# A change to a kernel

A Trainium2 kernel in raw Bass. Each change is traced through the code before it is run; then its result is given, and at the end why.

## The inputs

From the reference program:

~~~python
D_MODEL = 1024
BATCH = 1
SEQ = 1024
DEPTH = 1
DEC_BATCH = 8
DEC_SEQ = 16
PAST_LEN = 512
CHUNK = 64
QUERY_BLOCK = CHUNK
N_HEADS = 8
HEAD_DIM = 64
ATT_WIDTH = N_HEADS * HEAD_DIM
N_IDX_HEADS = 8
IDX_DIM = 64
MAX_TOPK = 256
D_RNN = D_MODEL
N_RNN_BLOCKS = 8
RNN_BLOCK = D_RNN // N_RNN_BLOCKS
CONV_WIDTH = 4
LRU_C = 8.0
N_GROUPS = 4
EXPERTS_PER_GROUP = 4
N_EXPERTS = N_GROUPS * EXPERTS_PER_GROUP
TOP_K_EXPERTS = 2
D_EXPERT = 256
ROPE_THETA = 10000.0
LN_EPS = 1e-5
DN_ALPHA = (2.0 * DEPTH) ** 0.25
DN_BETA = (8.0 * DEPTH) ** -0.25
SPLITS = (ATT_WIDTH, ATT_WIDTH, ATT_WIDTH, N_IDX_HEADS * IDX_DIM, IDX_DIM, N_IDX_HEADS,
          D_RNN, D_RNN, D_MODEL, D_MODEL)
D_IN_PROJ = int(sum(SPLITS))
SPLIT_POINTS = tuple(int(v) for v in np.cumsum(SPLITS)[:-1])
kernel_name = 'hybrid_dsa_rglru_hmoe_stream'
~~~

## The kernel

This version passes the check below. Parts that the changes do not touch are left out, as marked.

~~~python
import numpy as np
import concourse.bass as bass
from concourse import mybir
D = 1024
KB = D // 128
PROMPT, BATCH_S, SEQ_S, PAST = 1024, 8, 16, 512
TP = PROMPT // 128
TOK = PROMPT + BATCH_S * SEQ_S
TT = TOK // 128
H, HD = 8, 64
CHUNK = 64
LS = PAST + SEQ_S
# ... lines 13 to 15 left out
E, DE = 16, 256
MS = 192
MR = MS // 2
MT_MAX = TOK // MS
ALPHA = 2.0 ** 0.25
EPS = 1e-5
# ... lines 22 to 35 left out
def host_constants():
# ... lines 37 to 47 left out
    eps = np.full((128, 1), EPS, np.float32)
# ... lines 49 to 54 left out
def build(nc, I, O):
    f32, f32r, bf16, i32 = mybir.dt.float32, mybir.dt.float32r, mybir.dt.bfloat16, mybir.dt.int32
    ALU, ACT, AX = mybir.AluOpType, mybir.ActivationFunctionType, mybir.AxisListType
    def sb(name, shape, at, dt=f32):
        return nc.alloc_sbuf_tensor_at(name, shape, dt, offset=at)
# ... lines 60 to 66 left out
    A0 = 16512
# ... lines 68 to 76 left out
    MISC = small("misc", [128, 128 + 128 + 8 + 20 + 1 + 1 + 1])
# ... lines 78 to 81 left out
    VEC = small("channel_vectors", [128, KB, NV])
    HB = small("half_gate_biases", [128, KB, 2])
# ... lines 84 to 90 left out
    MX = small("row_max", [128, 8 * H + BATCH_S])
    NMX = small("minus_row_max", [128, 8 * H + BATCH_S])
    SUMS = small("row_sum", [128, 8 * H + BATCH_S])
    RSUM = small("inverse_row_sum", [128, 8 * H + BATCH_S])
    RTT = small("rope_tmp", [128, 256])
# ... lines 96 to 99 left out
    PRIO = MISC[:, 264:284]
    XHo = A1
    XLo = XHo + 36864
    R2 = XLo + 36864
# ... lines 104 to 122 left out
    SC = sb("scores", [128, o + LK], R5)
# ... lines 124 to 128 left out
    Z = sb("z", [128, 2, 256], R6 + 40960)
# ... lines 130 to 140 left out
    RKT = sb("rope_tmp_index_key", [128, 2, 64], b + 17408)
# ... lines 142 to 190 left out
    DP = D
    YACC = sb("y", [128, TT, DP], XLo)
# ... lines 193 to 199 left out
    LNP = sb("ln_params", [128, 4, D], M2)
    C0 = M2 + 16384
# ... lines 202 to 206 left out
    HOT_TOKEN = sb("token_by_expert", [128, 2, TT, 2, E], C0 + 2240 + 6 * 576, bf16)
# ... lines 208 to 215 left out
    G1 = sb("g1", [128, 12, TT], C0 + 6848)
    BEFORE = sb("earlier_tokens", [128, 128], A0)
    ONES = sb("ones", [128, 128], A0 + 512)
    ST = sb("ln_stats", [128, TT, 54], A0 + 1024)
    POSF = sb("position_in_expert", [128, 2, TT], A0 + 2976)
    GATES = sb("gates", [128, 2, TT], A0 + 3072)
    TILE0 = sb("first_token_of_tile", [128, TT], A0 + 3168)
    NMAXF = sb("largest_expert_f32", [128, 1], A0 + 3296)
    NMAX = sb("largest_expert", [128, 1], A0 + 3328, i32)
    GIDX = sb("row_source", [MR, 2, E], A0 + 3360, i32)
    ROWT = sb("row_token", [MR, 2, E], A0 + 3488, i32)
    ROWG = sb("row_gate", [MR, 2, E], A0 + 3616)
    ROWU = sb("row_unused", [MR, 2, E], A0 + 3744)
    ROWF = sb("row_token_f32", [MR, 2, E], C0 + 7616)
# ... lines 230 to 233 left out
    TTAB = sb("row_tables", [MR, 2, 2, E], A0 + 4256)
# ... lines 235 to 241 left out
    WOR = [sb(f"w_out_raw_{i}", [128, KB, WC], a) for i, a in enumerate((XLo + 7 * 4096, M3 + 32768))]
    assert M3 + 32768 + 8192 <= END
    XG = sb("expert_rows", [MR, 2, 2, DP], R2)
    XGT = sb("expert_rows_T", [128, 2, KB, 2, MS], R2 + 16384, f32r)
    XGTF = sb("expert_rows_T_whole", [128, KB, MS], R2 + 16384)
    YE = sb("expert_out", [MR, 2, 2, D], R2 + 40960)
    HE = sb("expert_hidden", [128, 2, 2, MS], R2 + 57344)
    SE = sb("expert_silu", [128, 2, 2, MS], R2 + 60416)
    assert R2 + 60416 + 3072 <= M2 + 2 * 4 * D
    WGH = sb("w_gate_up_hi", [128, KB, 2 * DE], XLo, f32r)
    WGL = sb("w_gate_up_lo", [128, KB, 2 * DE], XLo + 16384, f32r)
# ... lines 253 to 259 stand in the diff
    HEH = sb("expert_hidden_hi", [128, 2, MS], XHo + 32768, f32r)
    HEL = sb("expert_hidden_lo", [128, 2, MS], XHo + 34304, f32r)
    X1D = nc.dram_tensor("x1_by_token", (1 + TOK, D), f32, kind="Internal").ap()
    YSUM = nc.dram_tensor("x1_and_experts_by_token", (1 + TOK + 2 * MR, D), f32, kind="Internal").ap()
    FILLS = [YSUM[1 + TOK:1 + TOK + MR, :].rearrange("p (a b) -> p a b", b=256)]
    FILLS += [YSUM[1 + TOK + MR:, :].rearrange("p (a b) -> p a b", b=256)]
    FILLS += [X1D[0:1, :].rearrange("p (a b) -> p a b", b=256)]
    WG_D = I["w_gate_up"].rearrange("e (k p) n -> e p k n", p=128)
    WD_D = I["w_down"].rearrange("e (k p) n -> e p k n", p=128)
    PS = nc.alloc_psum_tensor("psum", [128, 8, 512], f32)
    s_block_stored = sem("block_stored")
    s_act_own = sem("act_own")
    s_attn_hi = sem("attn_hi")
# ... lines 273 to 285 left out
    s_dve_own = sem("dve_own")
# ... lines 287 to 305 left out
    s_y_stored = sem("y_stored")
# ... lines 307 to 324 left out
    s_rows_known = sem("rows_known")
# ... lines 326 to 336 left out
    s_std_ready = sem("std_ready")
# ... lines 338 to 362 left out
    s_y_ready = sem("y_ready")
# ... lines 364 to 378 left out
    s_down_lo = sem("down_lo")
# ... lines 380 to 382 left out
    s_expert_rows_loaded = [sem(f"expert_rows_loaded_{i}") for i in range(2)]
    s_expert_rows_turned = sem("expert_rows_turned")
    s_expert_rows_stored = sem("expert_rows_stored")
    s_gate_up_hi = sem("gate_up_hi")
    s_gate_up_lo = [sem(f"gate_up_lo_{m}") for m in range(4)]
# ... lines 388 to 394 left out
    s_expert_out = sem("expert_out")
    s_expert_out_kept = [sem(f"expert_out_kept_{i}") for i in range(2)]
    s_sums_loaded = [sem(f"sums_loaded_{i}") for i in range(4)]
    s_sums_begun = sem("sums_begun")
    s_mean_ready = sem("mean_ready")
# ... lines 400 to 500 left out
    def route(dve, v, link):
        def bc(x, n):
            return x.unsqueeze(2).broadcast_to([128, TT, n])
        def first_max(x, mx, tmp, tm, hot, prio, n):
            link(v.tensor_reduce(mx, x, AX.X, ALU.max))
            link(v.tensor_tensor(tmp, x, bc(mx, n), ALU.is_equal))
            link(v.tensor_tensor(tmp, tmp, prio.unsqueeze(1).broadcast_to([128, TT, n]), ALU.mult))
            link(v.tensor_reduce(tm, tmp, AX.X, ALU.max))
            link(v.tensor_tensor(hot, tmp, bc(tm, n), ALU.is_equal))
        lg, le = LG[:, :, 0:4], LG[:, :, 4:20].rearrange("p t (q i) -> p t q i", q=4)
        lm, tmp, hot = G16[:, 0, :, :], G16[:, 1, :, :], G16[:, 2:4, :, :]
        def over_experts(x):
            return x.unsqueeze(3).broadcast_to([128, 2, TT, E])
        first_max(lg, G1[:, 0, :], G4[:, 3, :, :], G1[:, 1, :], G4[:, 0, :, :], PRIO[:, 16:20], 4)
        v.tensor_tensor(G4[:, 1, :, :], lg, bc(G1[:, 0, :], 4), ALU.subtract).then_inc(s_route_steps, 1)
        link(v.tensor_scalar(G4[:, 3, :, :], G4[:, 0, :, :], 1.0, BIG, ALU.subtract, ALU.mult))
        link(v.tensor_tensor(lm.rearrange("p t (q i) -> p t q i", q=4), le,
# ... lines 518 to 530 stand in the diff
        link(v.tensor_tensor(G16[:, 0:2, :, :], hot, pos, ALU.mult))
        link(v.tensor_reduce(POSF[:, :, :], G16[:, 0:2, :, :], AX.X, ALU.add))
        mark_slots(v)
# ... lines 534 to 540 stand in the diff
        dve.wait_ge(s_act_once, GROUP_EXP)
        link(v.tensor_reduce(G1[:, 2, :], G4[:, 2, :, :], AX.X, ALU.add))
        link(v.reciprocal(G1[:, 3, :], G1[:, 2, :]))
        dve.wait_ge(s_act_once, PAIR_EXP)
        link(v.tensor_scalar(G1[:, 9, :], G1[:, 5, :], 1.0, ALPHA, ALU.add, ALU.mult))
        link(v.reciprocal(G1[:, 9, :], G1[:, 9, :]))
        link(v.tensor_tensor(GATES[:, 0, :], G1[:, 9, :], G1[:, 3, :], ALU.mult))
        link(v.tensor_tensor(GATES[:, 1, :], GATES[:, 0, :], G1[:, 5, :], ALU.mult))
        rest = GATES
        for i in range(3):
            link(v.tensor_copy(GATE_PART[:, i, :, :], rest[:, :, :]))
            if i < 2:
                link(v.tensor_tensor(GATE_REST[:, i, :, :], rest[:, :, :], GATE_PART[:, i, :, :], ALU.subtract))
                rest = GATE_REST[:, i, :, :]
        for i in range(3):
            last = v.tensor_tensor(HOT_GATE[:, :, :, i, :], hot, over_experts(GATE_PART[:, i, :, :]), ALU.mult)
        last.then_inc(s_at_slot, 1)
        v.tensor_copy(NMAX[:, :], NMAXF[:, :]).then_inc(s_rows_known, 1)
    def keep_row_gates(dve, v):
        dve.wait_ge(s_route_products, 3)
# ... lines 561 to 566 stand in the diff
        eng.wait_ge(s_gate_up_hi, 4 * e + m + 1)
        g.tensor_tensor(WGL[:, :, slice_of(m)], WG[e % 2][:, :, slice_of(m)], WGH[:, :, slice_of(m)].bitcast(f32),
                        ALU.subtract).then_inc(s_gate_up_lo[m], 1)
    def mark_slots(v):
# ... lines 571 to 575 left out
    with nc.Block() as block:
        @block.sync
        def _(sp):
            sp.dma_start(MISC[:, :], I["c_misc"]).then_inc(s_misc, 16)
            rows = [("conv_w", 4), ("conv_b", 1), ("b_rg_a", 1), ("b_rg_x", 1),
# ... lines 581 to 599 left out
            sp.dma_start(RBIAS[:, 0:4], I["b_router_group"].broadcast_to([128, 4])).then_inc(s_const, 16)
            sp.dma_start(RBIAS[:, 4:20], I["b_router_expert"].broadcast_to([128, 16])).then_inc(s_const, 16)
# ... lines 602 to 708 left out
            for t in range(TT - 3, TT):
                sp.wait_ge(s_w_out_lo, 2)
                sp.dma_start(YACC[:, t, 0:D], x_rows(t)).then_inc(s_xres[1], 16)
# ... lines 712 to 718 left out
            for j, name in enumerate(("ln1_g", "ln1_b", "ln2_g", "ln2_b")):
                sp.dma_start(LNP[:, j, :], I[name].broadcast_to([128, D])).then_inc(s_lnp, 16)
# ... lines 721 to 724 left out
            for name, r0, n in (("new_conv_prompt", 0, 3), ("new_conv_sample", 3, 24), ("new_h_prompt", 27, 1),
                                ("new_h_sample", 28, 8)):
                sp.dma_start(O[name], OUTR[r0:r0 + n, :]).then_inc(s_states_stored, 16)
            def begin_sums(t):
                sp.wait_ge(s_x1, t + 1)
                sp.dma_start(X1D[1 + 128 * t:1 + 128 * t + 128, :], YACC[:, t, 0:D]).then_inc(s_x1_kept, 16)
                sp.dma_start(YSUM[1 + 128 * t:1 + 128 * t + 128, :], YACC[:, t, 0:D]).then_inc(s_sums_begun, 16)
# ... lines 732 to 740 left out
            def expert_dma(i, par):
                e = 2 * i + par
                if not isinstance(e, int) or e + 2 < E:
                    for m in range(4):
                        sp.wait_ge(s_gate_up_lo[m], e + 1)
                    sp.dma_start(WG[par][:, :, :], of(WG_D, e + 2)).then_inc(s_gate_up_loaded[par], 16)
                    sp.wait_ge(s_down_lo, e + 1)
# ... lines 748 to 751 left out
                expert_dma(i, 0)
                expert_dma(i, 1)
            for i in (E // 2 - 2, E // 2 - 1):
# ... lines 755 to 763 stand in the diff
                        sp.wait_ge(s_ost, tile * 32)
# ... lines 765 to 778 stand in the diff
        @block.gpsimd
        def _(pool):
            g = nc.gpsimd
            step = [0]
            def link(ins):
                step[0] += 1
                ins.then_inc(s_pool_own, 1)
                pool.wait_ge(s_pool_own, step[0])
            def low_chunk(c, half):
# ... lines 788 to 790 left out
                g.tensor_tensor(WL[:, c % 2, ks, 0:w], WRAW[:, half, :, 0:w],
                                WH[:, c % 2, ks, 0:w].bitcast(f32), ALU.subtract).then_inc(s_chunk_lo, 1)
            g.memset(WQ[:, :, :], 0.0).then_inc(s_zero, 1)
            for c, (name, c0, w) in enumerate(CHUNKS):
                nh = 4
                for t in range(TT):
# ... lines 797 to 812 left out
                    tmp = RTT[:, 0:64 * nh].rearrange("p (h d) -> p h d", h=nh)
# ... lines 814 to 818 left out
                    g.tensor_tensor(r, r, tmp, ALU.add).then_inc(s_roped, 1)
            def split_piece(p_):
# ... lines 821 to 824 left out
                g.tensor_tensor(RLO[:, p_ % 2, :, :], RRAW[:, p_ % 2, :, :],
                                RHI[:, p_ % 2, :, :].bitcast(f32), ALU.subtract).then_inc(s_piece_split, 1)
# ... lines 827 to 831 left out
            pool.wait_ge(s_attn_lo, TP)
# ... lines 833 to 837 left out
            for c in range(1, NWC):
                for q in range(2):
                    ks = slice(4 * q, 4 * q + 4)
                    pool.wait_ge(s_w_out_hi, 2 * c + q + 1)
                    g.tensor_tensor(WOL[:, c % 2, ks, :], WOR[1][:, ks, :], WOH[:, c % 2, ks, :].bitcast(f32),
                                    ALU.subtract).then_inc(s_w_out_lo, 1)
            def gather_rows(par, column, done):
# ... lines 845 to 850 stand in the diff
            pool.wait_ge(s_fill, 16 * len(FILLS))
            pool.wait_ge(s_x1_kept, 16 * TT)
# ... lines 853 to 858 stand in the diff
            pool.wait_ge(s_rows_known, 2)
            pool.wait_ge(s_sums_begun, 16 * TT)
            for e in range(E):
                if e + 3 < E:
                    pool.wait_ge(s_expert_rows_turned, 4 * e + 8)
                    gather_rows(1 - e % 2, e + 3, s_expert_rows_loaded[1 - e % 2])
# ... lines 865 to 875 stand in the diff
                    pool.wait_ge(s_ox, 82 * j + 5 * e + 7)
                    gather_rows(0, 0, s_expert_rows_loaded[0])
                    pool.wait_ge(s_ov, tile * 5 + 5)
# ... lines 879 to 881 left out
        def _(pe):
# ... lines 883 to 1110 left out
            for i in range(BATCH_S + 2):
# ... lines 1112 to 1123 left out
                if 0 <= i - 1 < BATCH_S:
# ... lines 1125 to 1133 left out
                    for hp in range(4):
                        rows = slice(32 * hp, 32 * hp + 32)
# ... lines 1136 to 1138 left out
                if 0 <= i - 2 < BATCH_S:
# ... lines 1140 to 1145 left out
                    for k in range(5):
                        for hp in range(4):
                            rows, cols = slice(32 * hp, 32 * hp + 32), slice(128 * hp, 128 * hp + 128)
# ... lines 1149 to 1171 left out
            def router(t):
# ... lines 1173 to 1177 left out
                for k in range(KB):
                    rows = slice(32 * (k % 4), 32 * (k % 4) + 32)
# ... lines 1180 to 1273 left out
            def down_products(e, j):
                if j == 0:
                    if isinstance(e, int) and e == 0:
                        pe.wait_ge(s_rows_known, 4)
                    pe.wait_ge(s_down_lo, e + 1)
                    pe.wait_ge(s_hidden_lo, e + 1)
                wait(pe, s_expert_out, 4 * e + j - 1)
                h, nn = divmod(j, 2)
                rows, cols = slice(MR * h, MR * h + MR), slice(512 * nn, 512 * nn + 512)
# ... lines 1283 to 1297 left out
            pe.wait_ge(s_expert_out, 4 * E)
            pe.wait_ge(s_rows_known, 3)
            with pe.If(overflowing(pe)):
                with pe.Fori(0, MT_MAX - 1) as j_:
                    pe.wait_ge(s_at_slot, j_ * 6 + 13)
                    row_table(HOT_TOKEN, 2, 0, None)
                    row_table(HOT_GATE, 2, 2 * E, None).then_inc(s_route_products, 1)
# ... lines 1305 to 1311 stand in the diff
                                    c = MS * k + MR * h
                                    last = tr(PS[:, 4 + s, c:c + MR],
                                              XG[:, 0, h, 128 * (2 * s + k):128 * (2 * s + k) + 128], IDENT[0:MR, 0:MR])
# ... lines 1315 to 1320 left out
                        for j in range(4):
                            h, nn = divmod(j, 2)
# ... lines 1323 to 1327 left out
        def _(act):
            a_ = nc.scalar.activation
            step = [0]
            def link(ins):
                step[0] += 1
                ins.then_inc(s_act_own, 1)
                act.wait_ge(s_act_own, step[0])
            def mark(ins):
                step[0] += 1
                ins.then_inc(s_act_own, 1)
                return step[0]
            def high_chunk(c, half):
# ... lines 1340 to 1345 left out
                a_(WH[:, c % 2, ks, 0:w], WRAW[:, half, :, 0:w], ACT.Copy).then_inc(s_chunk_hi, 1)
            def high_x(t):
                for hf in range(2):
                    i = 2 * t + hf
                    act.wait_ge(s_x_transposed, i + 1)
                    a_(XH[:, 4 * hf:4 * hf + 4, 128 * t:128 * t + 128],
                       PS[:, 4 + i % 4, :].rearrange("p (k n) -> p k n", k=4), ACT.Copy).then_inc(s_x_hi, 1)
# ... lines 1353 to 1359 left out
            def store_turned(gi):
# ... lines 1361 to 1370 left out
                if t < TP or name != "qi":
# ... lines 1372 to 1374 left out
                    a_(dst[:, hp0:hp0 + 2, ts], ps[:, 0:256].rearrange("p (k n) -> p k n", k=2), ACT.Copy,
                       scale=-(HD ** -0.5) if name == "q" and t < TP else 1.0).then_inc(s_z_T_stored, 1)
# ... lines 1377 to 1396 left out
            def sample_index_step(i):
# ... lines 1398 to 1403 left out
                if 1 <= i <= BATCH_S:
# ... lines 1405 to 1407 left out
                    a_(RLD[:, b_ % 2, :], PS[:, 6:8, :].rearrange("p a b -> p (a b)")[:, 0:LK], ACT.Relu,
                       scale=HD ** -0.5).then_inc(s_smp_relu, 1)
# ... lines 1410 to 1460 left out
            for j in range(NPAIR + 3):
# ... lines 1462 to 1467 left out
                for a in (2 * j, 2 * j + 1) if j < NPAIR else ():
                    n = 128 * (ATT_ORDER[a // H] + 1)
                    act.wait_ge(s_max_done, a + 1)
                    a_(P[:, a % 3, 0:n], P[:, a % 3, 0:n], ACT.Exp, bias=MX[:, a:a + 1], scale=-1.0,
                       accum_out=SUMS[:, a:a + 1]).then_inc(s_exp_done, 1)
# ... lines 1473 to 1482 left out
            for i in range(BATCH_S + 3):
# ... lines 1484 to 1504 left out
                if 0 <= i - 1 < BATCH_S:
# ... lines 1506 to 1510 left out
                    a_(PD[:, b_ % 2, :], PS[:, 0:2, :].rearrange("p a b -> p (a b)")[:, 0:LK], ACT.Exp,
                       bias=NMX[:, a:a + 1], scale=HD ** -0.5, accum_out=SUMS[:, a:a + 1]).then_inc(s_smp_exp, 1)
# ... lines 1513 to 1527 left out
            for i, (kind, n, p0, np_) in list(enumerate(blocks))[NEARLY:]:
                if reader[kind] == "act":
# ... lines 1530 to 1549 left out
                    else:
                        link(last)
                        nw = PROMPT + BATCH_S * 19
                        a_(ACC[:, 0:nw], XP[:, 0:nw], ACT.Identity, scale=VEC[:, n, 0:1],
                           bias=VEC[:, n, 4:5]).then_inc(s_block_stored, 1)
                if kind == "gr":
                    for gt, dst in ((0, TA), (1, TI)):
                        for c in range(RB):
# ... lines 1558 to 1561 left out
                            last = a_(dst[:, RC * c:RC * c + RC], PS[:, 6 + j % 2, 0:RC], ACT.Tanh, scale=0.5,
                                      bias=HB[:, n, gt:gt + 1])
# ... lines 1564 to 1582 left out
            a_(MH[:, KB - 1, :], MERG[:, KB - 1, :], ACT.Copy).then_inc(s_merged_hi, 1)
            act.wait_ge(s_pe_once, STATES_TURNED)
            for hf in range(2):
                a_(OUTR[:, 512 * hf:512 * hf + 512], PS[0:36, 6 + hf, :], ACT.Copy).then_inc(s_act_once, 1)
            for c in range(1, NWC):
                high_w_out(c)
            def deviation(t):
                act.wait_ge(s_var_ready, t + 1)
                a_(ST[:, t, 50:51], ST[:, t, 49:50], ACT.Sqrt, bias=MISC[:, 284:285]).then_inc(s_std_ready, 1)
            def keep_router_parts(t):
                act.wait_ge(s_logit_products, 2 * t + 1)
                a_(RPARTS[:, t % 2, :], PS[:, 6 + t % 2, 0:128], ACT.Copy).then_inc(s_router_parts_kept, 1)
            for t in range(3):
                deviation(t)
            for j in range(2 * TT):
# ... lines 1598 to 1607 left out
                a_(X1T[:, t % 3, 4 * hf:4 * hf + 4, :],
                   PS[:, 4 + j % 2, :].rearrange("p (k n) -> p k n", k=4), ACT.Copy).then_inc(s_x1t, 1)
# ... lines 1610 to 1613 left out
            a_(G1[:, 5, :], G1[:, 4, :], ACT.Exp).then_inc(s_act_once, 1)
            def high_rows(i, par, q):
                e = 2 * i + par
                act.wait_ge(s_expert_rows_turned, 4 * e + q + 1)
                if q == 0:
                    wait(act, s_gate_up_products, 4 * (e - 1))
                a_(XGT[:, par, 2 * q:2 * q + 2, 0, :], PS[:, 4 + q % 2, 0:2 * MS].rearrange("p (k n) -> p k n", k=2),
                   ACT.Copy).then_inc(s_expert_rows_hi, 1)
            def high_slice(i, par, m):
                e = 2 * i + par
# ... lines 1624 to 1632 stand in the diff
                    high_rows(*after, 0)
                act.wait_ge(s_gate_sum, e + 1)
                a_(SE[:, par, :, :], SE[:, par, :, :], ACT.Silu).then_inc(s_silu, 1)
                if not last_one:
                    high_rows(*after, 1)
                    high_slice(*after, 0)
# ... lines 1639 to 1649 stand in the diff
                    high_slice(*after, 3)
                act.wait_ge(s_hidden_ready, e + 1)
                a_(HEH[:, :, :], HE[:, par, :, :], ACT.Copy).then_inc(s_hidden_hi, 1)
            act.wait_ge(s_x1_kept, 16 * TT)
# ... lines 1654 to 1659 left out
            expert_silu(0, 1)
            with act.Fori(1, E // 2 - 1) as i:
                expert_silu(i, 0)
# ... lines 1663 to 1668 stand in the diff
                    act.wait_ge(s_op, tile * 3 + 1)
                    for s in range(4):
                        last = a_(XGTF[:, 2 * s:2 * s + 2, :], PS[:, 4 + s, 0:2 * MS].rearrange("p (k n) -> p k n", k=2),
                                  ACT.Copy)
# ... lines 1673 to 1695 stand in the diff
            step = [0]
            def link(ins):
                step[0] += 1
                ins.then_inc(s_dve_own, 1)
                dve.wait_ge(s_dve_own, step[0])
            def low_chunk(c, halves=(0, 1)):
                w = CHUNKS[c][2]
                for half in halves:
                    ks = slice(4 * half, 4 * half + 4)
                    dve.wait_ge(s_chunk_hi, 2 * c + half + 1)
                    v.tensor_tensor(WL[:, c % 2, ks, 0:w], WRAW[:, half, :, 0:w], WH[:, c % 2, ks, 0:w].bitcast(f32),
                                    ALU.subtract).then_inc(s_chunk_lo, 1)
            for i in range(XT0):
# ... lines 1709 to 1711 left out
                v.tensor_tensor(XL[:, ks, ts], PS[:, 4 + i % 4, :].rearrange("p (k n) -> p k n", k=4),
                                XH[:, ks, ts].bitcast(f32), ALU.subtract).then_inc(s_x_lo, 1)
# ... lines 1714 to 1742 left out
            for t in range(TT):
# ... lines 1744 to 1750 left out
                z, tmp = Z[:, s, 0:64], RKT[:, s, :]
# ... lines 1752 to 1829 left out
            for j in range(NPAIR + 3):
                for a in (2 * j, 2 * j + 1) if j < NPAIR else ():
                    t = ATT_ORDER[a // H]
                    n = 128 * (t + 1)
                    bias = SC[:, SOFF[t]:SOFF[t] + n] if t >= 2 else B01[:, 128 * (1 - t):256]
                    dve.wait_ge(s_logits, a + 1)
                    wait(dve, s_p_turned, a - 2)
                    v.tensor_tensor_reduce(out=P[:, a % 3, 0:n], in0=PS[:, 2 * (a % 2):2 * (a % 2) + 2, :].rearrange("p a b -> p (a b)")[:, 0:n],
                                           in1=bias, scale=1.0, scalar=3.0e38, op0=ALU.add, op1=ALU.min,
                                           accum_out=MX[:, a:a + 1]).then_inc(s_max_done, 1)
# ... lines 1840 to 1985 left out
            def finish_norm(t):
                y = YACC[:, t, 0:D]
                dve.wait_ge(s_std_ready, t + 1)
                v.reciprocal(ST[:, t, 51:52], ST[:, t, 50:51])
                link(v.scalar_tensor_tensor(y, y, ST[:, t, 48:49], LNP[:, 0, :], ALU.subtract, ALU.mult))
                v.scalar_tensor_tensor(y, y, ST[:, t, 51:52], LNP[:, 1, :], ALU.mult, ALU.add).then_inc(s_x1, 1)
            for c in range(NWC):
                for t in range(TT):
# ... lines 1994 to 2007 left out
                    v.bn_aggr(ST[:, t, 48:50], ST[:, t, 0:6 * NWC]).then_inc(s_var_ready, 1)
# ... lines 2009 to 2018 left out
            def low_rows(e, q):
                par = e % 2
                dve.wait_ge(s_expert_rows_hi, 4 * e + q + 1)
                v.tensor_tensor(XGT[:, par, 2 * q:2 * q + 2, 1, :], PS[:, 4 + q % 2, 0:2 * MS].rearrange("p (k n) -> p k n", k=2),
                                XGT[:, par, 2 * q:2 * q + 2, 0, :].bitcast(f32), ALU.subtract).then_inc(s_expert_rows_stored, 1)
            def expert_out(e, j):
                par = e % 2
                h, nn = divmod(j, 2)
# ... lines 2027 to 2034 stand in the diff
                v.tensor_tensor(SE[:, par, :, :], PS[:, 0:2, 0:MS], LOWG[:, :, :], ALU.add).then_inc(s_gate_sum, 1)
                if e == 0:
                    keep_row_gates(dve, v)
                for q in range(4):
                    if e + 1 < E:
                        low_rows(e + 1, q)
                        if q == 2:
# ... lines 2042 to 2053 stand in the diff
                v.tensor_tensor(HE[:, par, :, :], HE[:, par, :, :], SE[:, par, :, :], ALU.mult).then_inc(s_hidden_ready, 1)
                dve.wait_ge(s_hidden_hi, e + 1)
                v.tensor_tensor(HEL[:, :, :], HE[:, par, :, :], HEH[:, :, :].bitcast(f32), ALU.subtract).then_inc(s_hidden_lo, 1)
            for m in range(2):
                low_slice(dve, v, 0, m)
            for q in range(4):
                low_rows(0, q)
            for m in range(2, 4):
# ... lines 2062 to 2069 stand in the diff
                with dve.Fori(0, MT_MAX - 1) as j_:
                    v.tensor_scalar(POSF[:, :, :], POSF[:, :, :], -float(MS), None, ALU.add).then_inc(s_ox, 1)
                    dve.wait_ge(s_ox, j_ * 82 + 1)
# ... lines 2073 to 2079 stand in the diff
                        tile = j_ * E + e_
                        done = j_ * 82 + e_ * 5 + 2
                        dve.wait_ge(s_ox, done)
                        v.tensor_scalar(SELM[:, :], PRIO[0:MR, 0:E], EC[:, :], None, ALU.is_equal).then_inc(s_ox, 1)
                        dve.wait_ge(s_ox, done + 1)
                        v.tensor_tensor(SELT[:, :, :, :].rearrange("p h v e -> p (h v) e"), TTAB[:, :, :, :].rearrange("p h v e -> p (h v) e"),
                                        SELM[:, :].unsqueeze(1).broadcast_to([MR, 4, E]), ALU.mult).then_inc(s_ox, 1)
                        dve.wait_ge(s_ox, done + 2)
                        v.tensor_reduce(SELF[:, :, :].rearrange("p h v -> p (h v)"), SELT[:, :, :, :].rearrange("p h v e -> p (h v) e"),
                                        AX.X, ALU.add).then_inc(s_ox, 1)
# ... lines 2090 to 2093 left out
                        v.scalar_tensor_tensor(ROWU[:, :, 0:1], tokens, 0.0, SPARE[:, :].unsqueeze(2), ALU.is_equal,
# ... lines 2095 to 2097 left out
                        v.tensor_tensor(ROWT[:, :, 0:1], ROWU[:, :, 0:1], tokens, ALU.add).then_inc(s_ox, 1)
                        dve.wait_ge(s_oa, tile * 2 + 2)
                        v.tensor_tensor(HE[:, 0, :, :], PS[:, 1, 0:2 * MS].rearrange("p (k n) -> p k n", k=2),
                                        SE[:, 0, :, :], ALU.mult).then_inc(s_ov, 1)
                        dve.wait_ge(s_op, tile * 3 + 3)
                        for j in range(4):
                            h, nn = divmod(j, 2)
# ... lines 2105 to 2121 stand in the diff
    "conv_w": (4, D), "conv_b": (1, D), "w_rg_a": (8, 128, 128), "b_rg_a": (1, D), "w_rg_x": (8, 128, 128),
    "b_rg_x": (1, D), "lru_lambda": (1, D), "w_branch_attn": (512, D), "w_branch_rnn": (D, D), "w_out": (D, D),
    "ln1_g": (1, D), "ln1_b": (1, D), "w_router_group": (D, 4), "b_router_group": (1, 4),
    "w_router_expert": (D, E), "b_router_expert": (1, E), "w_gate_up": (E, D, 2 * DE), "w_down": (E, DE, D),
    "ln2_g": (1, D), "ln2_b": (1, D)}
_OUTPUTS = [
    ("y_prompt", (PROMPT, D), (1, PROMPT, D)), ("y_sample", (128, D), (BATCH_S, SEQ_S, D)),
    ("new_k_prompt", (PROMPT, 512), (1, 1, PROMPT, H, HD)), ("new_v_prompt", (PROMPT, 512), (1, 1, PROMPT, H, HD)),
    ("new_k_idx_prompt", (PROMPT, 64), (1, 1, PROMPT, 64)), ("new_conv_prompt", (3, D), (1, 1, 3, D)),
    ("new_h_prompt", (1, D), (1, 1, D)),
# ... lines 2132 to 2134 left out
def kernel(**inputs):
# ... lines 2136 to 2138 left out
    arrays, I, O = {}, {}, {}
    data = {k: np.ascontiguousarray(np.asarray(inputs[k]).reshape(s)) for k, s in _DEPTH_FREE.items()}
    data.update(host_constants())
    for name, a in data.items():
        arrays["in_" + name] = a
        I[name] = nc.dram_tensor("in_" + name, a.shape, mybir.dt.from_np(a.dtype), kind="ExternalInput").ap()
    for name, shape, _ in _OUTPUTS:
        O[name] = nc.dram_tensor("out_" + name, shape, mybir.dt.float32, kind="ExternalOutput").ap()
# ... lines 2147 to 2149 left out
~~~

## The check

Each version is built for the chip and then run in the instruction-level simulator with its race detector on. The run must end, and the outputs must be finite and agree with the reference within bounds. A version can fail by a data race, a semaphore race, a deadlock, NaN or inf, wrong values, a read of memory that it has not written, or a refusal by the build. The simulator fills memory that was never written with NaN and refuses most reads of bytes that still belong to an earlier tile.

## Change 1, to the kernel above

~~~diff
--- before.py
+++ after.py
@@ -253,7 +253,17 @@
     LOWG = sb("gate_low_sums", [128, 2, MS], M3 + 32768)
     LOWU = sb("up_low_sums", [128, 2, MS], M3 + 34304)
     ZERO = sb("zeros", [MR, 256], A1 - 1024)
-    YT = sb("expert_sums", [128, TT, D], XHo)
+    NLATE_ROWS = 4
+    YT = [sb(f"expert_sums_{t}", [128, D], at_)
+          for t, at_ in enumerate([98496, 219328, 223424, 183488, 187584, 191680, 195776, 199872, 203968])]
+    YF = sb("late_rows", [MR, NLATE_ROWS, D], 28864)
+    NORM_SCRATCH = sb("norm_scratch", [128, 2, D], R2 + 16384)
+    TILE0X = sb("first_token_or_not_last", [128, 2, TT], A0 + 3216)
+    NOT_LAST = sb("row_not_last", [MR, 2, E], C0 + 384)
+    ROW_PROMPT = sb("late_row_in_prompt", [MR, 2, 2], C0 + 512, i32)
+    ROW_SAMPLE = sb("late_row_in_sample", [MR, 2, 2], C0 + 528, i32)
+    LATE_ROW = sb("late_row_f32", [MR, 2, 2], C0 + 544)
+    LATE_BELOW = sb("late_row_below_sample", [MR, 2, 2], C0 + 560)
     YT_LOADS = ((0, 1), (1, 2), (3, 3), (6, 3))
     WDH = sb("w_down_hi", [128, 2, D], XHo + 16384, f32r)
     WDL = sb("w_down_lo", [128, 2, D], XHo + 24576, f32r)
@@ -518,13 +528,17 @@
                              G4[:, 3, :, :].unsqueeze(3).broadcast_to([128, TT, 4, 4]), ALU.add))
         first_max(lm, G1[:, 6, :], tmp, G1[:, 7, :], hot[:, 0, :, :], PRIO[:, 0:16], 16)
         link(v.scalar_tensor_tensor(lm, hot[:, 0, :, :], -3.0 * BIG, lm, ALU.mult, ALU.add))
-        first_max(lm, G1[:, 8, :], tmp, G1[:, 7, :], hot[:, 1, :, :], PRIO[:, 0:16], 16)
+        first_max(lm, G1[:, 8, :], tmp, G1[:, 10, :], hot[:, 1, :, :], PRIO[:, 0:16], 16)
         link(v.tensor_tensor(PER_E[:, :, :].rearrange("p e t -> p t e"), hot[:, 0, :, :], hot[:, 1, :, :], ALU.add))
         v.tensor_tensor_scan(UPTO[:, :, :].rearrange("p e t -> p (e t)"), SMASK, PER_E[:, :, :].rearrange("p e t -> p (e t)"),
                              0.0, ALU.mult, ALU.add).then_inc(s_route_steps, 1)
         v.tensor_tensor(G1[:, 4, :], G1[:, 8, :], G1[:, 6, :], ALU.subtract).then_inc(s_route_steps, 1)
+        v.tensor_tensor(TILE0X[:, 0, :], G1[:, 7, :], G1[:, 10, :], ALU.is_gt)
+        link(v.tensor_tensor(TILE0X[:, 1, :], G1[:, 10, :], G1[:, 7, :], ALU.is_gt))
+        link(v.scalar_tensor_tensor(TILE0X[:, :, :], TILE0X[:, :, :], 4096.0,
+                                    TILE0[:, :].unsqueeze(1).broadcast_to([128, 2, TT]), ALU.mult, ALU.add))
         v.tensor_scalar(HOT_TOKEN[:, :, :, 0, :], hot, MISC[:, 285:286], None, ALU.mult)
-        v.tensor_tensor(HOT_TOKEN[:, :, :, 1, :], hot, over_experts(TILE0[:, :].unsqueeze(1).broadcast_to([128, 2, TT])), ALU.mult)
+        v.tensor_tensor(HOT_TOKEN[:, :, :, 1, :], hot, over_experts(TILE0X[:, :, :]), ALU.mult)
         v.tensor_copy(SLOTS[:, :], IOTA)
         dve.wait_ge(s_route_products, 1)
         pos = PS[:, 5, 0:E * TT].rearrange("p (e t) -> p t e", e=E).unsqueeze(1).broadcast_to([128, 2, TT, E])
@@ -534,7 +548,9 @@
         link(v.tensor_reduce(NMAXF[:, :], PS[:, 5, TT * E:TT * E + E], AX.X, ALU.max))
         dve.wait_ge(s_route_products, 2)
         link(v.tensor_reduce(ROWF[:, :, :], PS[0:MR, 2:4, 0:2 * E].rearrange("p h (v e) -> p h e v", v=2), AX.X, ALU.add))
-        v.tensor_copy(GIDX[:, :, :], ROWF[:, :, :]).then_inc(s_rows_known, 1)
+        link(v.tensor_scalar(NOT_LAST[:, :, :], ROWF[:, :, :], 4096.0, 4096.0, ALU.is_ge, ALU.mult))
+        v.tensor_tensor(GIDX[:, :, :], ROWF[:, :, :], NOT_LAST[:, :, :], ALU.subtract).then_inc(s_rows_known, 1)
+        link(v.tensor_tensor(ROWF[:, :, :], ROWF[:, :, :], NOT_LAST[:, :, :], ALU.subtract))
         link(v.scalar_tensor_tensor(ROWU[:, :, :], ROWF[:, :, :], 0.0, SPARE[:, :].unsqueeze(2).broadcast_to([MR, 2, E]),
                                     ALU.is_equal, ALU.mult))
         v.tensor_tensor(ROWT[:, :, :], ROWU[:, :, :], ROWF[:, :, :], ALU.add).then_inc(s_rows_known, 1)
@@ -561,6 +577,23 @@
         v.tensor_reduce(ROWG[:, :, :], PS[0:MR, 6:8, 0:3 * E].rearrange("p h (v e) -> p h e v", v=3), AX.X,
                         ALU.add).then_inc(s_rows_known, 1)
         dve.wait_ge(s_rows_known, 4)
+    def late_row_places(dve, v, link):
+        late = slice(E - 2, E)
+        link(v.tensor_tensor(LATE_ROW[:, :, :], ROWF[:, :, late], ROWU[:, :, late], ALU.add))
+        link(v.tensor_tensor(LATE_ROW[:, :, :], LATE_ROW[:, :, :], NOT_LAST[:, :, late], ALU.add))
+        v.tensor_scalar(ROW_PROMPT[:, :, :], LATE_ROW[:, :, :], -1.0, None, ALU.add)
+        link(v.tensor_scalar(LATE_BELOW[:, :, :], LATE_ROW[:, :, :], float(PROMPT + 1), 8192.0, ALU.is_lt, ALU.mult))
+        link(v.tensor_tensor(LATE_ROW[:, :, :], LATE_ROW[:, :, :], LATE_BELOW[:, :, :], ALU.add))
+        link(v.tensor_scalar(ROW_SAMPLE[:, :, :], LATE_ROW[:, :, :], -float(PROMPT + 1), None, ALU.add))
+    def row_stats(i, c):
+        if i < TT:
+            return ST[:, i, c:c + 1]
+        late = {0: 20, 1: 21, 2: 22, 50: 23}[c]
+        return ST[0:MR, i - TT, late:late + 1]
+    def rows_of(i):
+        return YT[i][:, :] if i < TT else XG[:, 0, i - TT, :] if i < TT + 2 else YE[:, 1, i - TT - 2, :]
+    def finished(i):
+        return YT[i][:, :] if i < TT else YF[:, i - TT, :]
     def slice_of(m):
         return slice(128 * m, 128 * m + 128)
     def low_slice(eng, g, e, m):
@@ -755,9 +788,26 @@
                 expert_dma(i, 0)
                 expert_dma(i, 1)
             for i in range(2):
-                sp.wait_ge(s_expert_out_kept[i], 32 * (E // 2))
+                sp.wait_ge(s_expert_out_kept[i], 32 * (E // 2 - 1))
+            for m in range(4):
+                sp.wait_ge(s_gate_up_lo[m], E - 1)
+            sp.wait_ge(s_down_lo, E - 1)
+            def load_sums():
+                for i, (t0, n) in enumerate(YT_LOADS):
+                    for t in range(t0, t0 + n):
+                        sp.dma_start(YT[t][:, :], YSUM[1 + 128 * t:1 + 128 * t + 128, :]).then_inc(s_sums_loaded[i], 16)
+            def store_tiles(before):
+                for t in range(TT):
+                    sp.wait_ge(s_y_ready, before + t + 1)
+                    sp.dma_start(O["y_prompt"][128 * t:128 * t + 128, :] if t < TP else O["y_sample"], YT[t][:, :]
+                                 ).then_inc(s_y_stored, 16)
+            load_sums()
+            store_tiles(0)
             sp.wait_ge(s_rows_known, 3)
+            sp.wait_ge(s_y_stored, 16 * (TT + 2 * NLATE_ROWS))
             with sp.If(overflowing(sp)):
+                for i in range(2):
+                    sp.wait_ge(s_expert_out_kept[i], 32 * (E // 2))
                 with sp.Fori(0, MT_MAX - 1) as j:
                     with sp.Fori(0, E) as e:
                         tile = j * E + e
@@ -765,14 +815,9 @@
                         sp.dma_start(WG[0][:, :, :], WG_D[bass.ds(e, 1)].rearrange("o p k n -> (o p) k n")).then_inc(s_ol, 16)
                         sp.dma_start(WD[0][:, :, :], WD_D[bass.ds(e, 1)].rearrange("o p k n -> (o p) k n")).then_inc(s_ol, 16)
                 sp.wait_ge(s_ost, 32 * E * (MT_MAX - 1))
-            for i, (t0, n) in enumerate(YT_LOADS):
-                sp.dma_start(YT[:, t0:t0 + n, :], YSUM[1 + 128 * t0:1 + 128 * (t0 + n), :].rearrange("(t p) d -> p t d", p=128)
-                             ).then_inc(s_sums_loaded[i], 16)
-            for t in range(TT):
-                sp.wait_ge(s_y_ready, t + 1)
-                sp.dma_start(O["y_prompt"][128 * t:128 * t + 128, :] if t < TP else O["y_sample"],
-                             YACC[:, t, 0:D]).then_inc(s_y_stored, 16)
-            sp.wait_ge(s_y_stored, 16 * TT)
+                load_sums()
+                store_tiles(TT + NLATE_ROWS)
+                sp.wait_ge(s_y_stored, 16 * (2 * TT + 2 * NLATE_ROWS))
             sp.wait_ge(s_states_stored, 16 * 4)
             for i in range(2):
                 sp.wait_ge(s_roped_stored[i], 16 * stores_before(NG, i))
@@ -845,6 +890,10 @@
                 for h in range(2):
                     g.indirect_dma_start(XG[:, par, h, :], None, X1D, bass.IndirectOffsetOnAxis(GIDX[:, h, column:column + 1], 0)
                                          ).then_inc(done, 16)
+            def gather_sums(par, column):
+                for h in range(2):
+                    g.indirect_dma_start(XG[:, par, h, :], None, YSUM, bass.IndirectOffsetOnAxis(ROWT[:, h, column:column + 1], 0)
+                                         ).then_inc(s_expert_rows_loaded[par], 16)
             def add_rows(par, h, column, done):
                 g.indirect_dma_start(YSUM, bass.IndirectOffsetOnAxis(ROWT[:, h, column:column + 1], 0), YE[:, par, h, :], None,
                                      compute_op=ALU.add).then_inc(done, 16)
@@ -853,6 +902,7 @@
             pool.wait_ge(s_states_stored, 16 * 4)
             pool.wait_ge(s_rows_known, 1)
             gather_rows(0, 0, s_expert_rows_loaded[0])
+            pool.wait_ge(s_expert_rows_loaded[0], 32)
             gather_rows(1, 1, s_expert_rows_loaded[1])
             pool.wait_ge(s_expert_rows_turned, 4)
             gather_rows(0, 2, s_expert_rows_loaded[0])
@@ -865,11 +915,29 @@
                 if e + 1 < E:
                     low_slice(pool, g, e + 1, 3)
                 wait(pool, s_expert_out_kept[1 - e % 2], 32 * ((e + 1) // 2))
+                if e == E - 1:
+                    pool.wait_ge(s_expert_rows_turned, 4 * E)
+                    for par in (1, 0):
+                        gather_sums(par, E - 2 + par)
+                    break
+                if e == E - 2:
+                    for i, (t0, n) in enumerate(YT_LOADS):
+                        pool.wait_ge(s_sums_loaded[i], 16 * n)
                 for h in range(2):
                     pool.wait_ge(s_expert_out, 4 * e + 2 * h + 2)
                     add_rows(e % 2, h, e, s_expert_out_kept[e % 2])
+            pool.wait_ge(s_y_stored, 16 * TT)
+            for i in range(NLATE_ROWS):
+                pool.wait_ge(s_y_ready, TT + i + 1)
+                for name, rows, last in (("y_prompt", ROW_PROMPT, PROMPT - 1), ("y_sample", ROW_SAMPLE, TOK - PROMPT - 1)):
+                    g.indirect_dma_start(O[name], bass.IndirectOffsetOnAxis(rows[:, i % 2, i // 2:i // 2 + 1], 0), YF[:, i, :], None,
+                                         bounds_check=last, oob_is_err=False).then_inc(s_y_stored, 16)
             pool.wait_ge(s_rows_known, 3)
             with pool.If(overflowing(pool)):
+                pool.wait_ge(s_y_stored, 16 * (TT + 2 * NLATE_ROWS))
+                for h in range(2):
+                    g.indirect_dma_start(YSUM, bass.IndirectOffsetOnAxis(ROWT[:, h, E - 1:E], 0), YE[:, 1, h, :], None
+                                         ).then_inc(s_expert_out_kept[1], 16)
                 pool.wait_ge(s_expert_out_kept[1], 32 * (E // 2))
                 for tile in range(E * (MT_MAX - 1)):
                     j, e = divmod(tile, E)
@@ -1305,7 +1373,7 @@
                     with pe.Fori(0, E) as e_:
                         tile = j_ * E + e_
                         pe.wait_ge(s_ol, tile * 32 + 32)
-                        pe.wait_ge(s_expert_rows_loaded[0], tile * 32 + 16 * E + 32)
+                        pe.wait_ge(s_expert_rows_loaded[0], tile * 32 + 16 * E + 64)
                         for s in range(4):
                             for k in range(2):
                                 for h in range(2):
@@ -1624,9 +1692,34 @@
                 act.wait_ge(s_gate_up_loaded[par], 16 * i + 16)
                 wait(act, s_gate_up_products, 4 * (e - 1) + m + 1)
                 a_(WGH[:, :, slice_of(m)], WG[par][:, :, slice_of(m)], ACT.Copy).then_inc(s_gate_up_hi, 1)
+            def norm_stats(i, again, n):
+                out = lambda t: NORM_SCRATCH[0:128 if t < TT else MR, t % 2, :]
+                before = again * (TT + NLATE_ROWS)
+                if i < n:
+                    if i < TT:
+                        load = [j for j, (t0, m) in enumerate(YT_LOADS) if t0 <= i < t0 + m][0]
+                        act.wait_ge(s_sums_loaded[load], 16 * YT_LOADS[load][1] * (again + 1))
+                    elif i < TT + 2:
+                        act.wait_ge(s_expert_rows_loaded[0], 16 * E + 32)
+                    else:
+                        act.wait_ge(s_expert_out, 4 * (E - 1) + 2 * (i - TT - 2) + 2)
+                    sum_step = mark(a_(out(i), rows_of(i), ACT.Copy, accum_out=row_stats(i, 0)))
+                if i >= 1:
+                    act.wait_ge(s_mean_ready, before + i)
+                    square_step = mark(a_(out(i - 1), rows_of(i - 1), ACT.Square, bias=row_stats(i - 1, 1),
+                                          accum_out=row_stats(i - 1, 2)))
+                if i < n:
+                    act.wait_ge(s_act_own, sum_step)
+                    a_(row_stats(i, 1), row_stats(i, 0), ACT.Copy, scale=-1.0 / D).then_inc(s_mean_ready, 1)
+                if i >= 1:
+                    act.wait_ge(s_act_own, square_step)
+                    eps = MISC[:, 286:287] if i - 1 < TT else MISC[0:MR, 286:287]
+                    a_(row_stats(i - 1, 50), row_stats(i - 1, 2), ACT.Sqrt, scale=1.0 / D, bias=eps).then_inc(s_std_ready, 1)
             def expert_silu(i, par, last_one=False):
                 e = 2 * i + par
                 after = (i + par, 1 - par)
+                if last_one:
+                    norm_stats(0, 0, TT + NLATE_ROWS)
                 act.wait_ge(s_gate_up_products, 4 * e + 2)
                 a_(LOWG[:, :, :], PS[:, 0:2, MS:2 * MS], ACT.Copy).then_inc(s_low_sums, 1)
                 if not last_one:
@@ -1639,11 +1732,15 @@
                     high_rows(*after, 2)
                     high_slice(*after, 1)
                     high_rows(*after, 3)
+                if last_one:
+                    norm_stats(1, 0, TT + NLATE_ROWS)
                 act.wait_ge(s_down_loaded[par], 16 * i + 16)
                 wait(act, s_down_products, 4 * e)
                 a_(WDH[:, :, :], WD[par][:, :, :], ACT.Copy).then_inc(s_down_hi, 1)
                 if not last_one:
                     high_slice(*after, 2)
+                if last_one:
+                    norm_stats(2, 0, TT + NLATE_ROWS)
                 act.wait_ge(s_gate_up_products, 4 * e + 4)
                 a_(LOWU[:, :, :], PS[:, 2:4, MS:2 * MS], ACT.Copy).then_inc(s_low_sums, 1)
                 if not last_one:
@@ -1663,6 +1760,8 @@
                 expert_silu(i, 1)
             expert_silu(E // 2 - 1, 0)
             expert_silu(E // 2 - 1, 1, True)
+            for i in range(3, TT + NLATE_ROWS + 1):
+                norm_stats(i, 0, TT + NLATE_ROWS)
             act.wait_ge(s_rows_known, 3)
             with act.If(overflowing(act)):
                 with act.Fori(0, E * (MT_MAX - 1)) as tile:
@@ -1673,23 +1772,8 @@
                     last.then_inc(s_oa, 1)
                     act.wait_ge(s_op, tile * 3 + 2)
                     a_(SE[:, 0, :, :], PS[:, 0, 0:2 * MS].rearrange("p (k n) -> p k n", k=2), ACT.Silu).then_inc(s_oa, 1)
-            link(a_(ST[:, 0, 53:54], MISC[:, 286:287], ACT.Sqrt))
-            for i in range(TT + 1):
-                out = lambda t: PS[:, 2 * (t % 2):2 * (t % 2) + 2, :].rearrange("p a b -> p (a b)")
-                if i < TT:
-                    load = [j for j, (t0, n) in enumerate(YT_LOADS) if t0 <= i < t0 + n][0]
-                    act.wait_ge(s_sums_loaded[load], 16)
-                    sum_step = mark(a_(out(i), YT[:, i, :], ACT.Copy, accum_out=ST[:, i, 0:1]))
-                if i >= 1:
-                    act.wait_ge(s_mean_ready, i)
-                    square_step = mark(a_(out(i - 1), YT[:, i - 1, :], ACT.Square, bias=ST[:, i - 1, 1:2],
-                                          accum_out=ST[:, i - 1, 2:3]))
-                if i < TT:
-                    act.wait_ge(s_act_own, sum_step)
-                    a_(ST[:, i, 1:2], ST[:, i, 0:1], ACT.Copy, scale=-1.0 / D).then_inc(s_mean_ready, 1)
-                if i >= 1:
-                    act.wait_ge(s_act_own, square_step)
-                    a_(ST[:, i - 1, 50:51], ST[:, i - 1, 2:3], ACT.Sqrt, scale=1.0 / D, bias=MISC[:, 286:287]).then_inc(s_std_ready, 1)
+                for i in range(TT + 1):
+                    norm_stats(i, 1, TT)
         @block.vector
         def _(dve):
             v = nc.vector
@@ -2027,8 +2111,22 @@
                 dve.wait_ge(s_down_products, 4 * e + j + 1)
                 if j == 0:
                     wait(dve, s_expert_out_kept[par], 32 * (e // 2))
-                v.tensor_scalar(YE[:, par, h, 512 * nn:512 * nn + 512], PS[0:MR, 6 + j % 2, :], ROWG[:, h, e:e + 1], None,
-                                ALU.mult).then_inc(s_expert_out, 1)
+                cols = slice(512 * nn, 512 * nn + 512)
+                if e == E - 1:
+                    dve.wait_ge(s_expert_rows_loaded[1], 16 * E + 32)
+                    v.scalar_tensor_tensor(YE[:, par, h, cols], PS[0:MR, 6 + j % 2, :], ROWG[:, h, e:e + 1], XG[:, par, h, cols],
+                                           ALU.mult, ALU.add).then_inc(s_expert_out, 1)
+                else:
+                    v.tensor_scalar(YE[:, par, h, cols], PS[0:MR, 6 + j % 2, :], ROWG[:, h, e:e + 1], None,
+                                    ALU.mult).then_inc(s_expert_out, 1)
+            def last_norm(i, again=0):
+                y = finished(i)
+                n = 128 if i < TT else MR
+                dve.wait_ge(s_std_ready, TT + again * (TT + NLATE_ROWS) + i + 1)
+                rstd = ST[:, i, 51:52] if i < TT else ST[0:MR, i - TT, 24:25]
+                link(v.reciprocal(rstd, row_stats(i, 50)))
+                link(v.scalar_tensor_tensor(y, rows_of(i), row_stats(i, 1), LNP[0:n, 2, :], ALU.add, ALU.mult))
+                v.scalar_tensor_tensor(y, y, rstd, LNP[0:n, 3, :], ALU.mult, ALU.add).then_inc(s_y_ready, 1)
             def expert_hidden(e):
                 par = e % 2
                 dve.wait_ge(s_low_sums, 2 * e + 1)
@@ -2042,12 +2140,17 @@
                             low_slice(dve, v, e + 1, 0)
                     if e > 0:
                         expert_out(e - 1, q)
+                if e == 0:
+                    late_row_places(dve, v, link)
                 if e + 1 < E:
                     low_slice(dve, v, e + 1, 1)
                 dve.wait_ge(s_down_hi, e + 1)
                 v.tensor_tensor(WDL[:, :, :], WD[par][:, :, :], WDH[:, :, :].bitcast(f32), ALU.subtract).then_inc(s_down_lo, 1)
                 if e + 1 < E:
                     low_slice(dve, v, e + 1, 2)
+                else:
+                    last_norm(0)
+                    last_norm(1)
                 dve.wait_ge(s_low_sums, 2 * e + 2)
                 link(v.tensor_tensor(HE[:, par, :, :], PS[:, 2:4, 0:MS], LOWU[:, :, :], ALU.add))
                 dve.wait_ge(s_silu, e + 1)
@@ -2062,8 +2165,14 @@
                 low_slice(dve, v, 0, m)
             for e in range(E):
                 expert_hidden(e)
+            last_norm(2)
             for j in range(4):
                 expert_out(E - 1, j)
+                if j < 2:
+                    last_norm(3 + j)
+            for i in range(5, TT + NLATE_ROWS):
+                last_norm(i)
+            dve.wait_ge(s_rows_known, 3)
             with dve.If(overflowing(dve)):
                 for i in range(2):
                     dve.wait_ge(s_expert_out_kept[i], 32 * (E // 2))
@@ -2073,7 +2182,9 @@
                     mark_slots(v)
                     v.memset(EC[:, :], float(E))
                     dve.wait_ge(s_route_products, j_ + 4)
-                    v.tensor_reduce(TTAB[:, :, 0, :], PS[0:MR, 2:4, 0:2 * E].rearrange("p h (v e) -> p h e v", v=2), AX.X, ALU.add)
+                    link(v.tensor_reduce(TTAB[:, :, 0, :], PS[0:MR, 2:4, 0:2 * E].rearrange("p h (v e) -> p h e v", v=2), AX.X, ALU.add))
+                    link(v.tensor_scalar(NOT_LAST[:, :, :], TTAB[:, :, 0, :], 4096.0, 4096.0, ALU.is_ge, ALU.mult))
+                    v.tensor_tensor(TTAB[:, :, 0, :], TTAB[:, :, 0, :], NOT_LAST[:, :, :], ALU.subtract)
                     v.tensor_reduce(TTAB[:, :, 1, :], PS[0:MR, 2:4, 2 * E:5 * E].rearrange("p h (v e) -> p h e v", v=3), AX.X,
                                     ALU.add).then_inc(s_ox, 1)
                     with dve.Fori(0, E) as e_:
@@ -2105,17 +2216,8 @@
                             v.tensor_scalar(YE[:, 0, h, 512 * nn:512 * nn + 512], PS[0:MR, 4 + j, :], ROWG[:, h, 0:1], None,
                                             ALU.mult).then_inc(s_ov, 1)
                         dve.wait_ge(s_ost, tile * 32 + 32)
-            for i in range(TT + 1):
-                if i < TT:
-                    dve.wait_ge(s_mean_ready, i + 1)
-                    v.scalar_tensor_tensor(YACC[:, i, 0:D], YT[:, i, :], ST[:, i, 1:2], LNP[:, 2, :], ALU.add, ALU.mult).then_inc(s_dve_own, 1)
-                    step[0] += 1
-                if i >= 1:
-                    t = i - 1
-                    y = YACC[:, t, 0:D]
-                    dve.wait_ge(s_std_ready, TT + t + 1)
-                    link(v.reciprocal(ST[:, t, 51:52], ST[:, t, 50:51]))
-                    v.scalar_tensor_tensor(y, y, ST[:, t, 51:52], LNP[:, 3, :], ALU.mult, ALU.add).then_inc(s_y_ready, 1)
+                for t in range(TT):
+                    last_norm(t, 1)
 _DEPTH_FREE = {
     "x_prompt": (PROMPT, D), "x_sample": (128, D), "cache_k": (BATCH_S, PAST, 512), "cache_v": (BATCH_S, PAST, 512),
     "cache_k_idx": (BATCH_S, PAST, 64), "state_conv": (24, D), "state_h": (8, D), "w_in": (D, ZIN),
~~~

### Trace

1. Hunks in order.
- Buffers: `YT` becomes nine tiles at fixed addresses. `YF`, `NORM_SCRATCH`, `TILE0X`, `NOT_LAST`, `ROW_PROMPT`, `ROW_SAMPLE`, `LATE_ROW`, `LATE_BELOW` are new.
- `route`: second priority in `G1[:, 10]`, 4096 added to the token base of the choice that is not last.
- Row table: 4096 stripped into `NOT_LAST`.
- Helpers `late_row_places`, `row_stats`, `rows_of`, `finished`.
- SP: sums loaded and tiles stored before the overflow branch, and again inside it.
- Pool: `gather_sums`, one wait after the first gather, expert 15 not added, eight bounded scatters.
- PE: overflow row wait raised by 32.
- ACT: `norm_stats` interleaved with expert 15, on SBUF scratch.
- DVE: `expert_out` of 15 adds `XG`, `last_norm` interleaved, links in the overflow loop.

2. Addresses. `TILE0X` is 2*9*4 = 72 bytes, A0+3216 to 3288, below `NMAXF` at 3296; `TILE0` ends at 3204. `NOT_LAST` is 128 bytes, C0+384 to 512, and the four small tables end at C0+576. The owners of C0+384..576 are left out, as are the `WG` and `WD` addresses. If A1 is 28864, `YF` ends at 45248 = XHo+16384, where `WDH` begins, and `WGL` ends at 98496, where `YT[0]` begins; R2 = 102592 closes it. The constants fit that reading exactly. `YT[3..8]` spans 24576 bytes, one `WG` plus one `WD`, matching the waits `s_gate_up_lo[m] >= 15` and `s_down_lo >= 15`. The printed lines give no collision.

3. Does bf16 lose the flag? `HOT_TOKEN` holds 4096 + 128t. At 4096 the bf16 spacing is 32, and 128t is a multiple. Column sums, at most 4096 + 1152, are exact in fp32. `is_ge 4096` separates them, since plain tokens reach only 1152. Exact.

4. Which choice is flagged? `TILE0X[:,0]` is 1 where `G1[7] > G1[10]`, so where the first choice has the greater priority. `first_max` takes the greatest priority among ties, which for a first maximum is the lower index. So the lower expert is "not last". The two flag writes precede the linked consumer on the DVE; the link waits on the later write, and the queue is strict FIFO. `G1[10]` is within 12 rows.

5. Row table. `GIDX` is ROWF minus `NOT_LAST`, after a link on `NOT_LAST`. ROWF is then stripped in place after that read, with a link before ROWU. Increments of `s_rows_known` remain GIDX 1, ROWT 2, NMAX 3, ROWG 4. Unchanged meaning.

6. Sum loading. Parity 0 adds for e = 0,2,..,12 make 7*32 = 224; parity 1 for 1,3,..,13 make 224. SP waits 32*(8-1) = 224 on each, so YSUM holds experts 0..13. Can expert 14's add overtake? At e = 14 the pool waits `s_sums_loaded[i] >= 16*n`, with n = 1, 2, 3, 3, before `add_rows`. Closed. SP needs the low slices of expert 14 and its down split, none of which needs these sums, so no cycle here.

7. Pool at e = 15. It waits `s_expert_out_kept[0] >= 32*8 = 256`, so expert 14's adds landed, and `s_expert_rows_turned >= 64`, so both XG halves have been read. It gathers rows of 15 into XG[1] and 14 into XG[0]. Each parity had 8 gathers, 256; the new one makes 288 = 16*E+32, the value DVE and ACT wait for. The overflow PE wait of 16*E+64 counts one more gather. Agrees. The added wait for 32 after the first gather meets exactly its own two DMAs.

8. Expert 15 output: PSUM times ROWG plus XG, one PSUM tensor and one SBUF tensor, all from partition 0, legal. YE[1] was last read by expert 13's add; `wait(... 32*7)` closes it. Tokens shared by 14 and 15 get both contributions, since XG[1] was gathered after 14's adds.

9. ACT/DVE interlock. `norm_stats(0)` needs only loaded tiles. `norm_stats(1)` comes before down_hi 16, and needs ACT's own mean. `last_norm(0)` and `(1)` need std 10 and 11, produced by `norm_stats(1)` and `(2)`; the latter precedes LOWU and needs nothing from those norms. `last_norm(2)` follows `hidden_ready` 16 and `hidden_hi` 16, so ACT reaches `norm_stats(3)`. `expert_out(15,0..1)` brings `s_expert_out` to 62, which trip i = 11 awaits; i = 12 awaits 64. `last_norm(3)` and `(4)` need trips 4 and 5, before that. No cycle.

10. Scratch. `NORM_SCRATCH` is 8192 bytes at R2+16384, inside the 12288 bytes of XGT parity 0. Expert 15 uses parity 1, and `s_gate_up_products >= 60` was awaited for expert 14. Writes to t%2 are separated by the `square_step` wait. Means: trip i waits count i; middle trip i = 6 reads tile 5 after six means; last trip 13 has no sum, so `sum_step` is not used. `ST` columns 20 to 24 and index up to 3 are in range. DVE writes over YT only after std, which follows the completed square.

11. Late stores. `s_y_stored` gets 144 from SP; pool waits 144, then adds 8*16, and SP waits 16*17 = 272. YF slot i is awaited at `TT+i+1`. Prompt indices 0..1023 pass the bound; sample tokens 1025..1152 give 0..127. Tokens below 1025 get +8192 for the sample table; flagged rows get +4096. A spare row at least 1153 gives 1152 and 128, both out of bounds. The SPARE values are left out, but FILLS places spare rows from 1+TOK. Every token has one last expert, so valid targets are unique between the scatters. Spare rows of YSUM are filled, so the gathers are finite.

12. Overflow branch. Inside `dve.Fori(0, MT_MAX - 1)`, five trips, `link` waits for a fixed `step[0]` on `s_dve_own`. On trip 0 the wait is exact. On trip 1 the count is already past it, so `NOT_LAST` may read TTAB before its reduction lands. The Trainium skill's Vector page states that the pipeline drain does not make same-engine read-after-write safe. Later `last_norm(t, 1)` waits are also too low. That is a fault, met only when some expert has more than 192 rows. Mean load is 1152*2/16 = 144, so the margin is 48 rows. The actual maximum depends on inputs whose generator is left out.

13. Weighing. The only fault is the static link in the overflow loop, off the path unless an expert overflows. On the ordinary path the riskiest access is expert 14's accumulate into YSUM beside the early YT loads; the pool's four `s_sums_loaded` waits close it. Unprinted overlaps at C0+384 and in the fixed YT addresses leave some risk. The forecast is a pass, with a race in the overflow path as the main alternative.

Verdict before the run: it passes the check (chance of passing: 73 in 100).

### Result

The version was refused by the build.

~~~text
AssertionError: SBUF tensor first_token_or_not_last_206 offset=19728 not aligned to 32
  line 2249, in kernel: build(nc, I, O)
  line 261, in build: TILE0X = sb("first_token_or_not_last", [128, 2, TT], A0 + 3216)
  line 59, in sb: return nc.alloc_sbuf_tensor_at(name, shape, dt, offset=at)
~~~

## Trying a fix

The build refuses `first_token_or_not_last` because offset 19728 is not a multiple of 32. `A0 = 16512` is 516 times 32, but the new `TILE0X` line adds 3216, which is 100.5 times 32. The gap cannot serve: A0+3200 meets `TILE0`, which ends at A0+3204, and 72 bytes from A0+3232 pass `NMAXF` at A0+3296. The same slip stands in `ROW_SAMPLE` (C0+528) and `LATE_BELOW` (C0+560), because `C0` is aligned: `G1` at C0+6848 was accepted. A repair must supply aligned storage without new overlap between values in use at the same time. Rows 2 and 3 of `G1` hold exactly `[128, 2, TT]`; printed code first writes them after `HOT_TOKEN` is formed. The four 16-byte tables can pair up inside two aligned 32-byte tensors over their present bytes.

~~~diff
--- before.py
+++ after.py
@@ -259,10 +259,10 @@
     YF = sb("late_rows", [MR, NLATE_ROWS, D], 28864)
     NORM_SCRATCH = sb("norm_scratch", [128, 2, D], R2 + 16384)
-    TILE0X = sb("first_token_or_not_last", [128, 2, TT], A0 + 3216)
+    TILE0X = G1[:, 2:4, :]
     NOT_LAST = sb("row_not_last", [MR, 2, E], C0 + 384)
-    ROW_PROMPT = sb("late_row_in_prompt", [MR, 2, 2], C0 + 512, i32)
-    ROW_SAMPLE = sb("late_row_in_sample", [MR, 2, 2], C0 + 528, i32)
-    LATE_ROW = sb("late_row_f32", [MR, 2, 2], C0 + 544)
-    LATE_BELOW = sb("late_row_below_sample", [MR, 2, 2], C0 + 560)
+    LATE_PLACES = sb("late_row_places", [MR, 2, 2, 2], C0 + 512, i32)
+    ROW_PROMPT, ROW_SAMPLE = LATE_PLACES[:, 0, :, :], LATE_PLACES[:, 1, :, :]
+    LATE_VALUES = sb("late_row_values", [MR, 2, 2, 2], C0 + 544)
+    LATE_ROW, LATE_BELOW = LATE_VALUES[:, 0, :, :], LATE_VALUES[:, 1, :, :]
     YT_LOADS = ((0, 1), (1, 2), (3, 3), (6, 3))
     WDH = sb("w_down_hi", [128, 2, D], XHo + 16384, f32r)
~~~

Every printed address of the change is then a multiple of 32, and no byte outside `G1` or the present C0+512 to C0+576 is added. The `G1` rows are rewritten by the DVE only after later linked instructions, so their reuse is ordered. The views keep their shapes and indexing. Left-out uses of those rows or of C0+384 to C0+576 remain a risk, as does the fixed `link` count in the overflow loop. A pass is more likely than not. Chance of passing: 66 in 100.

The patched version stopped with an error in the simulator.

~~~text
RuntimeError: Attempt to update semaphore #141 y_stored in software dma but it must start at 0 and instead its value is 144
~~~

### A second try, on top of the first

The alignment fault is gone; a second fault that the refusal hid now shows. The message says that a software DMA found `s_y_stored` at 144 where it must start at 0. `store_tiles(0)` issues nine SP stores of 16 each: 144. The pool waits for that count, and its first bounded scatter then increments the same semaphore, by the change's line ending `.then_inc(s_y_stored, 16)`. The Trainium skill's DMA page wants a dedicated semaphore, 0 at first use. A repair must count the eight scatters on one that pool DMAs started at 0. Allocating another fails: the build runs out at `s_ost`. `s_expert_out_kept[0]` serves: pool adds alone have brought it to 32*8 = 256, awaited before the scatters, which make it 256+128 = 384.

~~~diff
--- before.py
+++ after.py
@@ -805,5 +805,6 @@
             store_tiles(0)
             sp.wait_ge(s_rows_known, 3)
-            sp.wait_ge(s_y_stored, 16 * (TT + 2 * NLATE_ROWS))
+            sp.wait_ge(s_y_stored, 16 * TT)
+            sp.wait_ge(s_expert_out_kept[0], 32 * (E // 2) + 16 * 2 * NLATE_ROWS)
             with sp.If(overflowing(sp)):
                 for i in range(2):
@@ -818,5 +819,5 @@
                 load_sums()
                 store_tiles(TT + NLATE_ROWS)
-                sp.wait_ge(s_y_stored, 16 * (2 * TT + 2 * NLATE_ROWS))
+                sp.wait_ge(s_y_stored, 16 * 2 * TT)
             sp.wait_ge(s_states_stored, 16 * 4)
             for i in range(2):
@@ -932,8 +933,8 @@
                 for name, rows, last in (("y_prompt", ROW_PROMPT, PROMPT - 1), ("y_sample", ROW_SAMPLE, TOK - PROMPT - 1)):
                     g.indirect_dma_start(O[name], bass.IndirectOffsetOnAxis(rows[:, i % 2, i // 2:i // 2 + 1], 0), YF[:, i, :], None,
-                                         bounds_check=last, oob_is_err=False).then_inc(s_y_stored, 16)
+                                         bounds_check=last, oob_is_err=False).then_inc(s_expert_out_kept[0], 16)
             pool.wait_ge(s_rows_known, 3)
             with pool.If(overflowing(pool)):
-                pool.wait_ge(s_y_stored, 16 * (TT + 2 * NLATE_ROWS))
+                pool.wait_ge(s_expert_out_kept[0], 32 * (E // 2) + 16 * 2 * NLATE_ROWS)
                 for h in range(2):
                     g.indirect_dma_start(YSUM, bass.IndirectOffsetOnAxis(ROWT[:, h, E - 1:E], 0), YE[:, 1, h, :], None
~~~

Only pool DMAs now touch `s_expert_out_kept[0]`, and only SP stores touch `s_y_stored`. The scatters follow the pool's wait for 256, so they cannot satisfy or race an earlier wait for 224 or 256; the overflow waits for 256 stay true at 384. SP still ends after every late row, and no semaphore is added. The bounded scatter, the final values and the overflow loop's fixed link counts remain untested, so a pass is likely but not sure. Chance of passing: 78 in 100.

The patched version passed the check.

The pass confirms both repairs together: the aligned places, and the scatters counted on `s_expert_out_kept[0]`. The patched version was not run on a chip. The two patches together cure both faults and give up no overlap. "Allocating another fails: the build runs out at `s_ost`" rests on no run printed here. That only the pool's DMAs raise `s_expert_out_kept[0]` is read from the printed lines.

## Why change 1 failed

The rule is the allocator's: an SBUF offset, placed as `sb` places it here, must be a multiple of 32. It is asserted inside `build`, before the kernel can run. Before the change, every printed hand-written offset kept to that grid.

The second rule, which the simulator enforces, is that a semaphore must be at zero when a software DMA first updates it. Before the change, SP's stores alone incremented `s_y_stored` in the printed lines, and the pool's DMAs kept to their own semaphores.

On a chip. The build refuses this version, so no program exists and nothing reaches a chip.

The trace in hindsight. Step 2 went wrong. It computed "A0+3216 to 3288, below `NMAXF` at 3296" and tested only for overlap; that any free byte offset is legal was assumed.

The printed offsets show the grid: 512, 1024, 2976, 3072, 3168, 3296, 3328 and 3360 from A0 are all multiples of 32, and so is 16512. `NMAXF` holds 4 bytes, yet `NMAX` starts 32 later. Against that, 3216 stands out at once, as do 528 and 560, which step 2 lumped into "end at C0+576".

Step 11 had the second fault in hand: "`s_y_stored` gets 144 from SP; pool waits 144, then adds 8*16". Its totals are right, but it did not ask whether a software DMA may begin on a semaphore that SP's DMAs have already raised.

Step 13 named possible overlaps as the remaining placement risk and left alignment out. Its statement that "The only fault is the static link in the overflow loop" was therefore false: neither fault that the runs showed needs an overflow.

Step 12 found another fault, the Python-time count in `link` inside `dve.Fori(0, MT_MAX - 1)`. The patched version leaves it as it was. Whether the check's inputs enter that branch is not shown, so the pass alone does not clear it.

To carry over. When a change places SBUF tensors at hand-written offsets, reduce each absolute offset modulo 32 as well as checking its byte range against its neighbours. Existing offsets that are all multiples of 32, even after 4-byte tensors, show the allocator's grid. When a change lets the pool's DMAs count on an existing semaphore, check also that it stands at 0 when the first of them updates it.
